# A change to a kernel

A Trainium2 kernel in raw Bass. Each change is traced through the code before it is run; then its result is given, and at the end why.

## The inputs

From the reference program:

~~~python
D_MODEL = 1024
BATCH = 1
SEQ = 256
DEPTH = 2
N_A_LAYERS = DEPTH // 2
N_B_LAYERS = DEPTH - N_A_LAYERS
D_FF = 4 * D_MODEL
NORM_EPS = 1e-6
CHUNK = 128
SGU_WIDTH = D_MODEL
SGU_GROUPS = 8
SGU_GROUP_DIM = SGU_WIDTH // SGU_GROUPS
N_HEADS = 16
N_KV_HEADS = 4
HEADS_PER_GROUP = N_HEADS // N_KV_HEADS
HEAD_DIM = D_MODEL // N_HEADS
CMP_BLOCK = 32
CMP_STRIDE = 16
CMP_HIDDEN = 4 * HEAD_DIM
SEL_BLOCK = 64
N_SELECT = 16
WINDOW = 512
Q_BLOCK = 16
N_BRANCH = 3
FORCE_SCORE = 1e4
DEPTH_2 = 1
GRID_W = 64
CTX_LEN = 256
D_MIX = D_MODEL
GLA_WIDTH = D_MIX // 2
GLA_HEADS = 4
GLA_DV = GLA_WIDTH // GLA_HEADS
GLA_DK = GLA_DV // 2
GLA_QK = GLA_HEADS * GLA_DK
GLA_LOWRANK = 16
GLA_TAU = 16.0
GLA_CHUNK = 64
SC_WIDTH = D_MIX - GLA_WIDTH
D_FF_2 = 2816
EPS = 1e-6
COL_K = 0
COL_V = COL_K + GLA_QK
COL_AF = COL_V + GLA_WIDTH
COL_AB = COL_AF + GLA_LOWRANK
COL_Q = COL_AB + GLA_LOWRANK
COL_OG = COL_Q + GLA_QK
COL_SB = COL_OG + GLA_WIDTH
COL_SC = COL_SB + SC_WIDTH
def setup_inputs(seed=0):
    out = dict(first_inputs(seed))
    for name, value in second_inputs(seed + 1).items():
        if name != "x":
            out[name + "_2"] = value
    return out
def setup_inputs(seed=0):
    import zlib
    import numpy as np
    out = dict(_drawn_inputs(seed))
    spreads = {}
    factors = {'a_ln_b': 3.484,
     'cmp_b1': 5.343,
     'cmp_b2': 3.077,
     'ctx_2': 3.372,
     'b_ada_2': 4.681,
     'g_post_mix_2': 3.356,
     'g_post_ffn_2': 3.361,
     'b_af_2': 5.338,
     'b_ab_2': 5.387,
     'g_head_2': 8.0,
     'b_sc_2': 32.502,
     'b_cf_2': 8.0}
    for name, (base, spread) in spreads.items():
        noise = np.random.default_rng([zlib.crc32(name.encode()), seed]).standard_normal(out[name].shape)
        drawn = base * np.exp(spread * noise) if base else spread * noise
        out[name] = jnp.asarray(drawn.astype(out[name].dtype))
    for name, factor in factors.items():
        out[name] = (out[name] * factor).astype(out[name].dtype)
    return out
~~~

## The kernel

This version passes the check below. Parts that the changes do not touch are left out, as marked.

~~~python
import concourse.bass as bass
from concourse import mybir
F32 = mybir.dt.float32
F32R = mybir.dt.float32r
BF16 = mybir.dt.bfloat16
I8 = mybir.dt.int8
ALU = mybir.AluOpType
ACT = mybir.ActivationFunctionType
AX = mybir.AxisListType
P = 128
T = 256
D = 1024
KT = D // P
EPS = 1e-6
NEG = -1e30
CH = 2048
WARM_LEVEL, WARM_BOUNDARY = 3, 16
RAW = 6
SPL = 3
MIDS = (6, 4, 5)
ADA_BANK = 7
X_BANKS = (4, 5, 0, 1)
CTX_BANKS = (2, 3, 7, 0)
STAGES = ["x", "gmlp", "ffn0", "attn", "ffn1", "gla", "ffn2"]
class Plan:
    def __init__(self):
        self.src, self.kind, self.order = [], [], []
        self.nm, self.na, self.ab, self.um = [], [], [], []
        self.width = []
        self.bank = []
        self.turn = 0
    def restart(self):
        self.turn = 0
    def m(self, src, mids=1, width=CH):
        self.nm.append(len(self.src))
        self.um.append(len(self.bank))
        for _ in range(mids):
            self.bank.append(MIDS[self.turn % 3])
            self.turn += 1
        self.kind.append("M")
        self.order.append(len(self.nm) - 1)
        self.width.append(width)
        self.src.append(src)
        return len(self.nm) - 1
    def a(self, src, b):
        self.na.append(len(self.src))
        self.ab.append(b)
        self.kind.append("A")
        self.order.append(len(self.na) - 1)
        self.src.append(src)
    def last_use(self, bank, before=None):
        n = len(self.bank) if before is None else before
        return max([v + 1 for v in range(n) if self.bank[v] == bank], default=0)
def cols(w, c0, n=256):
    return w.rearrange("(k p) n -> p k n", p=P)[:, :, c0:c0 + n]
def rows(w, r0, n=2):
    return w.rearrange("(k p) n -> p k n", p=P)[:, r0:r0 + n, :]
def build(nc, I, out, upto="ffn2"):
    stage_n = STAGES.index(upto)
    def has(s):
        return stage_n >= STAGES.index(s)
    pl = Plan()
    ada_w = {0: I["ada_w"][0], 1: I["ada_w"][1], 2: I["w_ada_2"][0], "kv": I["kv_ada_w"]}
    BATCH = [(0, 0), (0, 2048), (0, 3072), (1, 0), (0, 5120), ("kv", 0), (1, 2048), (1, 3072), (1, 5120),
             (2, 0), (2, 2048), (2, 3072), (2, 5120)]
    S0, G0A, S0B, S1, G0B, SKV, G1A, S1B, G1B, S2, G2A, S2B, G2B = range(13)
    CTX = 13
# ... lines 68 to 74 stand in the diff
        return sum(CHUNKS[v] for v in range(b + 1) if on_pe(v) == on_pe(b))
    def sums_before(b):
        return sum(not on_pe(v) for v in range(b))
    def ada_load():
        a = len(pl.na)
        b = max(v for v in range(13) if FIRST[v] <= a)
        w, c0 = BATCH[b]
        i = a - FIRST[b]
        w = ada_w[w].rearrange("(k p) n -> p k n", p=P)
        if b in GATES:
            pl.a(w[:, 2 * i:2 * i + 2, c0:c0 + 1024], b)
        else:
            pl.a(w[:, i:i + 1, c0:c0 + 2048], b)
    def ada_loads(n):
        for _ in range(n):
            ada_load()
    ada_loads(8)
# ... lines 92 to 98 stand in the diff
                M_U.append(pl.m(cols(I["a_w_in"][0], 256 * (j - 4))))
            else:
                M_AO.append(pl.m(rows(I["a_w_out"][0], 2 * (j - 8)), 0))
    M_FF = {}
    FF_ADA = {0: [2, 1, 1, 2, 1, 1, 2, 1, 1, 2, 1, 1, 2, 1, 1, 0], 1: [2, 2, 2, 1, 2, 1, 2, 2, 2, 2, 1, 2, 1, 2, 0, 0]}
    FF_ENDS = {0: {6: S1, 9: G0B, 14: SKV}, 1: {1: G1B, 6: S2, 9: G2A, 14: S2B}}
    def ends_at(f, c):
        return FF_ENDS[f].get(c)
    def ffn_loads(f):
        pl.restart()
        win, wout = I["ff_w_in"][f], I["ff_w_out"][f]
        M_FF[f] = pl.m(cols(win, 0))
        pl.m(cols(win, 256))
        for c in range(16):
            pl.m(rows(wout, 2 * c), 0)
            ada_loads(FF_ADA[f][c])
            if c < 14:
                pl.m(cols(win, 256 * (c + 2)))
    if has("ffn0"):
        ffn_loads(0)
    if has("attn"):
        pl.restart()
        kv_cols = lambda j: cols(I["kv_w"], 256 * j)
        M_KC, M_VC, M_KS = [pl.m(kv_cols(j)) for j in (0, 1, 2)]
        late = []
        for src, mids, width in ([(kv_cols(j), 1, CH) for j in (4, 3, 5)] +
                                 [(cols(I["b_w_in"][0], 256 * c), 1, CH) for c in range(4)] +
                                 [(cols(I["b_w_in"][0], 1024, 48), 1, 384)] +
                                 [(rows(I["cmp_w1"][j], 8 * c, 8), 0, CH) for j in range(2) for c in range(2)]):
            ada_loads(1)
            late.append(pl.m(src, mids, width))
        M_KW, M_VS, M_VW, *M_Q = late[:7]
        M_GT, M_CW = late[7], [late[8:10], late[10:12]]
        M_BO = [pl.m(rows(I["b_w_out"][0], 2 * j), 0) for j in range(4)]
    if has("ffn1"):
        ffn_loads(1)
    if has("gla"):
        pl.restart()
        w2 = I["w_in_2"][0]
        M_K2 = pl.m(cols(w2, 0), 2)
        M_V2 = [pl.m(cols(w2, 256 + 256 * j), 2) for j in range(2)]
        M_AL = pl.m(cols(w2, 768, 128), 2, 1024)
        M_Q2 = pl.m(cols(w2, 800))
        M_OG = [pl.m(cols(w2, 1056 + 256 * j)) for j in range(2)]
        M_SC = [pl.m(cols(w2, 2080 + 256 * j)) for j in range(2)]
        M_SX = [pl.m(cols(w2, 2592 + 256 * j)) for j in range(2)]
        M_SB = [pl.m(cols(w2, 1568 + 256 * j)) for j in range(2)]
        WO_ORDER = (2, 3, 0, 1)
        M_WO = [pl.m(rows(I["w_out_2"][0], 2 * j), 0) for j in WO_ORDER]
        ada_loads(4)
        O_BANKS, MS_BANKS = [4, 5], [7, 6]
    if has("ffn2"):
        wup, wdn = I["w_up_2"][0], I["w_down_2"][0]
        CF = wdn.shape[0] // 256
# ... lines 153 to 227 left out
    wT = r("wT", [P, 8, P])
# ... lines 229 to 236 left out
    v_tm = rK("v_tm", [P, 2, D])
# ... lines 238 to 244 left out
    NC, NCP, HD, NG, NH = 15, 16, 64, 4, 16
# ... lines 246 to 321 left out
    ps = [nc.alloc_psum_tensor(f"bank{i}", [P, 512], F32) for i in range(8)]
# ... lines 323 to 340 left out
    BIAS = [C_ADAB + {0: 0, 1: 48, "kv": 96, 2: 112}[w] + c0 // P for w, c0 in BATCH]
    (A_N0, G_N1, A_N2, G_N3, A_KV, A_N4, G_N5, A_N6, G_N7, A_N8, A_N9, G_N10, A_N11, G_N12) = range(14)
    COEFS = {S0: (A_N0, C_NORM[0][0]), G0A: (G_N1, C_NORM[0][1]), S0B: (A_N2, C_NORM[0][2]), G0B: (G_N3, C_NORM[0][3]),
             S1: (A_N4, C_NORM[1][0]), SKV: (A_KV, C_KVN), G1A: (G_N5, C_NORM[1][1]), S1B: (A_N6, C_NORM[1][2]),
             G1B: (G_N7, C_NORM[1][3]), S2: (A_N8, C_PREMIX), CTX: (A_N9, C_PREMIX), G2A: (G_N10, C_POSTMIX),
             S2B: (A_N11, C_PREFFN), G2B: (G_N12, C_POSTFFN)}
# ... lines 347 to 349 left out
    s_vT, s_vec = sem("vec_transposed"), sem("vec_ready")
# ... lines 351 to 357 left out
    s_wsT, s_wTc, s_wT = sem("ws_transposed"), sem("ws_copied"), sem("ws_masked")
    s_mix, s_oa = sem("mixed"), sem("gmlp_out_split")
# ... lines 360 to 383 left out
    U_GMLP, U_FF0, U_ATT, U_FF1, U_GLA, U_FF2 = range(6)
    N_UPD = [0, 1, 2, 3, 4, 5, 6][stage_n]
    GAIN_BANKS = {U_GMLP: (4, 5), U_FF0: (4, 4), U_ATT: (4, 5), U_FF1: (4, 4), U_GLA: (4, 5), U_FF2: (7, 5)}
# ... lines 387 to 406 left out
    with block:
# ... lines 408 to 446 left out
        def _(act):
# ... lines 448 to 455 left out
            act.wait_ge(s_vec, 1)
# ... lines 457 to 480 left out
            def splits(upto_m):
                while split_next[0] < min(upto_m, NM):
                    hi(split_next[0])
                    split_next[0] += 1
# ... lines 485 to 495 left out
            def root_of(sums, tt):
                n_v[0] += 1
                act.wait_ge(s_v, n_v[0])
                act.activation(root[:, tt:tt + 1], sums[:, tt, 1:2], ACT.Sqrt, scale=0.25 / D, bias=sv[:, 0, tt:tt + 1])\
                   .then_inc(s_root, 1)
            def use_roots():
                act.activation(dull[:, :], eps[:, :], ACT.Sqrt)
            def y_squares(u, m):
                for i in range(4):
                    if i < 3:
                        act.wait_ge(s_yb, 3 * u + i + 1)
                    else:
                        act.wait_ge(s_mm, m + 1)
                    act.activation(junk[i], ps[i][:, :], ACT.Square, accum_out=ssy[:, i // 2, i % 2:i % 2 + 1]).then_inc(s_sqy, 1)
                    if i % 2:
                        act.wait_ge(s_sqy, 4 * u + i + 1)
                        root_of(ssy, i // 2)
            def x_squares(u):
                for i in range(4):
                    if u < 0:
                        act.wait_ge(s_x0, 16)
                    else:
                        act.wait_ge(s_x, 4 * u + i + 1)
                    act.activation(junk[i], x[:, i // 2, 512 * (i % 2):512 * (i % 2) + 512], ACT.Square,
                                   accum_out=ssx[:, i // 2, i % 2:i % 2 + 1]).then_inc(s_sqx, 1)
                    if i % 2:
                        act.wait_ge(s_sqx, 4 * (u + 1) + i + 1)
                        root_of(ssx, i // 2)
            def ctx_squares():
                act.wait_ge(s_ctx, 16)
                for i in range(4):
                    act.activation(junk[i], ctx_tm[:, i // 2, 512 * (i % 2):512 * (i % 2) + 512], ACT.Square,
                                   accum_out=ssc[:, i // 2, i % 2:i % 2 + 1]).then_inc(s_sqc, 1)
            def modulate(o, c, shift, transposed, banks=X_BANKS):
                act.wait_ge(s_mod, (S2 if shift == CTX else shift) + 1)
                for kt in range(KT):
                    if kt % 2 == 0:
                        act.wait_ge(transposed[0], transposed[1] + kt // 2 + 1)
                    if o:
                        act.wait_ge(s_h, 8 * (o - 1) + kt + 1)
                    act.activation(t32[:, kt, :], ps[banks[kt // 2]][:, T * (kt % 2):T * (kt % 2) + T], ACT.Identity,
                                   scale=coef[:, c, kt:kt + 1], bias=mod[:, shift, kt:kt + 1])\
                       .then_inc(s_t, 1)
            act.wait_ge(s_const, 5)
            x_squares(-1)
            ada_row(S0)
            splits(3)
            modulate(0, A_N0, S0, (s_xT, 0))
            if has("gmlp"):
                for j in range(4):
                    m = M_V[j]
                    act.wait_ge(s_mm, m + 1)
                    act.activation(v_tm[:, :, 256 * j:256 * j + 256], ps[pl.bank[pl.um[m]]][:, :].rearrange("p (t n) -> p t n", t=2),
                                   ACT.Gelu_apprx_tanh).then_inc(s_mid, 1)
                    splits(m + 4)
                for j in range(4):
                    m = M_U[j]
                    act.wait_ge(s_mm, m + 1)
                    act.activation(u_fm[:, 2 * j:2 * j + 2, :], ps[pl.bank[pl.um[m]]][:, :].rearrange("p (k t) -> p k t", t=T),
                                   ACT.Gelu_apprx_tanh).then_inc(s_mid, 1)
                    splits(m + 4)
# ... lines 557 to 563 stand in the diff
                gain_row(U_GMLP, 1)
                splits(M_AO[3] + 3)
                ada_row(S0B)
                y_squares(U_GMLP, M_AO[3])
            def ffn(f, u):
                m0, c0 = M_FF[f], 16 * f
                u0 = pl.um[m0]
                def epi(c):
                    m = m0 + (2 * c - 1 if c else 0)
                    act.wait_ge(s_mm, m + 1)
                    if c0 + c > 0:
                        act.wait_ge(s_fh, c0 + c)
                        act.wait_ge(s_fsq, c0 + c)
                    act.activation(fr[:, :], ps[pl.bank[u0 + c]][:, :], ACT.Relu).then_inc(s_mid, 1)
                    act.wait_ge(s_mid, u0 + c + 1)
                    if c0 + c > 0:
                        act.wait_ge(s_fact, c0 + c)
                    act.activation(fm[:, :], fr[:, :], ACT.Square).then_inc(s_fsq, 1)
                for c in range(16):
                    epi(c)
                    if c == 15:
                        gain_row(u, 0)
                    splits(m0 + 2 * c + 4)
                    if ends_at(f, c - 1) is not None:
                        ada_row(ends_at(f, c - 1))
                    if c == 4 and f == 1 and has("gla"):
                        ctx_squares()
                    if c == 6 and f == 1 and has("gla"):
                        n_v[0] += 1
                        act.wait_ge(s_v, n_v[0])
                        act.activation(root[:, :], sv[:, 0, :], ACT.Sqrt).then_inc(s_root, 1)
                gain_row(u, 1)
                y_squares(u, m0 + 31)
            if has("ffn0"):
                x_squares(U_GMLP)
                modulate(1, A_N2, S0B, (s_xT, 4))
                splits(M_FF[0] + 3)
                ffn(0, U_FF0)
            if has("attn"):
                x_squares(U_FF0)
                act.dma_start(w2k[:, :, 0:HD], I["cmp_w2"][0].rearrange("(k p) n -> p k n", p=P)).then_inc(s_aw, 16)
                act.dma_start(w2k[:, :, HD:P], I["cmp_w2"][0].rearrange("(k p) n -> p k n", p=P)).then_inc(s_aw, 16)
                act.dma_start(w2v[:, :, :], I["cmp_w2"][1].rearrange("(k p) n -> p k n", p=P)).then_inc(s_aw, 16)
                act.dma_start(b2k[0:HD, :], I["cmp_b2"][0].rearrange("(p a) -> p a", a=1)).then_inc(s_aw, 16)
                act.dma_start(b2k[HD:P, :], I["cmp_b2"][0].rearrange("(p a) -> p a", a=1)).then_inc(s_aw, 16)
                act.dma_start(b2v[:, :], I["cmp_b2"][1:2].broadcast_to([NCP, HD])).then_inc(s_aw, 16)
                modulate(2, A_KV, SKV, (s_xT, 8))
                splits(M_KC + 3)
                modulate(3, A_N4, S1, (s_xT, 8))
                def mid_of(m):
                    return ps[pl.bank[pl.um[m]]]
                def evac(m, dst, view):
                    act.wait_ge(s_mm, m + 1)
                    act.activation(dst, view(mid_of(m)), ACT.Copy).then_inc(s_mid, 1)
                two = lambda b: b[:, :].rearrange("p (k t) -> p k t", k=2)
# ... lines 619 to 650 left out
                for j in range(2):
                    act.wait_ge(s_htT, j + 1)
                    for nt in range(2):
                        act.activation(hid[:, j, nt, :], ps[2 + j][:, WIN * nt:WIN * nt + WIN], ACT.Gelu_apprx_tanh,
                                       bias=vec[:, C_B1 + 2 * j + nt:C_B1 + 2 * j + nt + 1]).then_inc(s_hid, 1)
                def exps(h):
                    hb = h % 2
                    act.wait_ge(s_nb, h + 1)
                    for qt in range(2):
                        for br in range(3):
                            c = 3 * qt + br
                            p_ = pp[:, hb, part(qt, br)]
                            ins = act.activation(p_, p_, ACT.Exp, bias=nb[:, hb, c:c + 1], scale=HD ** -0.5,
# ... lines 664 to 698 left out
            if has("gla"):
# ... lines 700 to 705 left out
                modulate(5, A_N8, S2, (s_xT, 16))
# ... lines 707 to 734 left out
                for b in range(4):
                    act.activation(lt[b], lt[b], ACT.Ln, bias=one1[:, 0:1], scale=1.0).then_inc(s_la, 1)
# ... lines 737 to 755 left out
                for j in range(2):
                    ins = act.activation(qi[:, 2 + j, :], bx[:, 2 + j, :], ACT.Exp, bias=tot[:, j:j + 1], scale=-1.0 / 16)
# ... lines 758 to 767 left out
                for b in range(2):
                    act.activation(n4[:, 2 * b:2 * b + 2, :], two(ps[MS_BANKS[b]]), ACT.Ln, bias=eps[:, 0:1], scale=D / P)\
# ... lines 770 to 776 left out
                ada_row(G2B)
                y_squares(U_GLA, M_WO[3])
            if has("ffn2"):
# ... lines 780 to 782 left out
                def conv_epi(c):
# ... lines 784 to 789 left out
                    for k in range(2):
                        b_, w_ = C_BCF + 2 * c + k, C_WCF + 22 * 4 + 2 * c + k
                        ins = act.activation(cvt[:, k, :], bank[:, T * k:T * k + T], ACT.Identity,
                                             bias=vec[:, b_:b_ + 1], scale=vec[:, w_:w_ + 1])
# ... lines 794 to 809 left out
        def _(dve):
# ... lines 811 to 823 left out
            def mac(a):
# ... lines 825 to 835 left out
                c0 = 0 if b < S2 else 8
                if b in GATES:
                    w0, w1 = (raw[:, n % RAW, 1024 * k:1024 * k + 1024] for k in range(2))
                    s0, s1 = (csil[:, c0 + 2 * i + k:c0 + 2 * i + k + 1] for k in range(2))
                    if i:
                        link(dve.scalar_tensor_tensor(out=to[:, :], in0=w0, scalar=s0, in1=to[:, :], op0=ALU.mult, op1=ALU.add))
                    else:
                        link(dve.tensor_scalar(to[:, :], w0, s0, None, ALU.mult))
                    ins = dve.scalar_tensor_tensor(out=to[:, :], in0=w1, scalar=s1, in1=to[:, :], op0=ALU.mult, op1=ALU.add)
                else:
                    w, s = raw[:, n % RAW, :], csil[:, c0 + i:c0 + i + 1]
                    if i:
                        ins = dve.scalar_tensor_tensor(out=to[:, :], in0=w, scalar=s, in1=to[:, :], op0=ALU.mult, op1=ALU.add)
# ... lines 849 to 852 left out
            def splits(upto_m):
                while split_next[0] < min(upto_m, NM):
                    n = next_load[0]
                    if pl.kind[n] == "M":
                        lo(pl.order[n])
                        split_next[0] += 1
                    elif not on_pe(pl.ab[pl.order[n]]):
                        mac(pl.order[n])
                    next_load[0] += 1
            n_v = [0]
            def first_half(sums, tt):
                n_v[0] += 1
                dve.tensor_scalar(sv[:, 0, tt:tt + 1], sums[:, tt, 0:1], 0.25 / D, 0.25 * EPS, ALU.mult, ALU.add).then_inc(s_v, 1)
                dve.wait_ge(s_v, n_v[0])
            def rsqrt(sums, tt):
                t = slice(tt, tt + 1)
                v, q, r = sv[:, 1, t], sv[:, 2, t], root[:, t]
                link(dve.scalar_tensor_tensor(out=v, in0=sums[:, tt, 1:2], scalar=0.25 / D, in1=sv[:, 0, t], op0=ALU.mult, op1=ALU.add))
                dve.wait_ge(s_root, n_v[0])
                link(dve.scalar_tensor_tensor(out=q, in0=r, scalar=r, in1=v, op0=ALU.mult, op1=ALU.add))
                link(dve.reciprocal(q, q))
                return r, q
            def update_x(u):
                dve.wait_ge(s_gain, 2 * u + 2)
                for tt in range(2):
# ... lines 878 to 888 left out
                    for half in range(2):
                        dve.wait_ge(s_tmp, 4 * u + 2 * tt + half + 1)
                        x_ = x[:, tt, 512 * half:512 * half + 512]
                        dve.tensor_tensor(x_, x_, tmp[:, half, :], ALU.add).then_inc(s_x, 1)
# ... lines 893 to 913 left out
            def gain_diag(u, c):
                if u:
                    dve.wait_ge(s_x, 4 * u)
                d_ = tmp[:, :, :].rearrange("p a (k n) -> p (a k) n", n=P)
                dve.tensor_tensor(d_, ident[:, :].rearrange("p (a n) -> p a n", a=1).broadcast_to([P, KT, P]),
                                  coef[:, c, :].rearrange("p (k a) -> p k a", a=1).broadcast_to([P, KT, P]), ALU.mult).then_inc(s_diag, 1)
            def coefs(b):
                c, g = COEFS[b]
                if b in GATES:
                    return dve.tensor_tensor(coef[:, c, :], mod[:, b, 0:8], vec[:, g:g + 8], ALU.mult)
                return dve.scalar_tensor_tensor(out=coef[:, c, :], in0=mod[:, b, 8:16], scalar=1.0, in1=vec[:, g:g + 8],
                                                op0=ALU.add, op1=ALU.mult)
            def mods(b):
                dve.wait_ge(s_col, b + 1)
                n = 8 if b in GATES else 16
                grid = lambda a: a.rearrange("p (g n) -> p g n", n=4)
                bias = grid(vec[:, BIAS[b]:BIAS[b] + n])
                if b == S2:
                    dve.tensor_tensor(grid(mod[:, CTX, 0:n]), ada_sums(b, 1), bias, ALU.add)
                dve.tensor_tensor(grid(mod[:, b, 0:n]), ada_sums(b), bias, ALU.add).then_inc(s_read, 1)
                dve.wait_ge(s_read, b + 1)
                if b == S2:
                    coefs(CTX)
                coefs(b).then_inc(s_mod, 1)
                dve.wait_ge(s_mod, b + 1)
            def vectors(i):
                dve.wait_ge(s_vT, i + 1)
                dve.tensor_copy(vec[:, V0[i]:V0[i + 1]], ps[2 + i % 2][:, 0:NV[i]]).then_inc(s_vec, 1)
            vectors(0)
            dve.wait_ge(s_const, 5)
            marks = ident[:, :].rearrange("p (g r) -> p g r", r=32)
            dve.tensor_copy(sel4[:, :].rearrange("p (g c) -> p g c", c=2), marks[:, :, 0:2])
            dve.tensor_tensor(sel2[:, :], marks[:, 0:2, 0], marks[:, 2:4, 0], ALU.add).then_inc(s_sel, 1)
            dve.wait_ge(s_cpad0, 1)
            dve.wait_ge(s_sg, 1)
            dve.tensor_copy(cpad[:, 0, :, 0], csil[:, 0:8]).then_inc(s_cp, 1)
            dve.tensor_copy(cpad[:, 1, :, 0], csil[:, 8:16]).then_inc(s_cp, 1)
            dve.tensor_copy(cpad[:, 1, :, 1], csil[:, 16:24]).then_inc(s_cp, 1)
            norm_x(0)
            for i in range(1, 6):
                vectors(i)
            dve.wait_ge(s_vec, 6)
            splits(1)
            mods(S0)
            split_h(0, hh, hl)
            splits(3)
            if has("gmlp"):
                for j in range(8):
                    splits(min(j + 4, 8))
                    if j == 3:
                        for b in range(2):
                            dve.wait_ge(s_wsT, b + 1)
                            dve.tensor_copy(wT[:, 4 * b:4 * b + 4, :], ps[b][:, :].rearrange("p (g t) -> p g t", g=4)).then_inc(s_wTc, 1)
                    if j == 4:
                        dve.wait_ge(s_mid, pl.um[M_V[3]] + 1)
                        dve.wait_ge(s_gm, 64)
                        for tt in range(2):
                            for f in range(2):
                                link(dve.bn_stats(bst[:, tt, f, :], v_tm[:, tt, 512 * f:512 * f + 512]))
                        link(dve.bn_aggr(mv[:, 0, :], bst[:, 0, :, :]))
# ... lines 974 to 979 stand in the diff
                link(dve.scalar_tensor_tensor(out=lr[:, 2, :], in0=lr[:, 3, :], scalar=1.5, in1=lr[:, 1, :], op0=ALU.add, op1=ALU.mult))
                for tt in range(2):
                    link(dve.tensor_scalar(v_tm[:, tt, :], v_tm[:, tt, :], mv[:, tt, 0:1], lr[:, 2, tt:tt + 1], ALU.subtract, ALU.mult))
# ... lines 983 to 990 stand in the diff
                for b in range(4):
                    dve.wait_ge(s_mix, b + 1)
# ... lines 993 to 999 stand in the diff
                dve.wait_ge(s_oa, 4)
                splits(M_AO[3] + 3)
                update_x(U_GMLP)
            def ffn(f, u, gain_of):
                m0, c0 = M_FF[f], 16 * f
                mid0 = pl.um[m0]
                def epi(c):
                    dve.wait_ge(s_mid, mid0 + c + 1)
                    if c >= 3:
                        dve.wait_ge(s_mm, m0 + 2 * (c - 3) + 3)
                    dve.tensor_tensor(fhi[:, c % 3, :], fr[:, :], fr[:, :], ALU.mult).then_inc(s_fh, 1)
                    dve.wait_ge(s_fh, c0 + c + 1)
                    dve.wait_ge(s_fsq, c0 + c + 1)
                    dve.tensor_tensor(flo[:, c % 3, :], fm[:, :], fhi[:, c % 3, :], ALU.subtract).then_inc(s_fact, 1)
                for c in range(16):
                    epi(c)
                    splits(m0 + 2 * c + 4)
                    if ends_at(f, c - 1) is not None and c < 15:
                        mods(ends_at(f, c - 1))
                    if c == 5 and f == 1 and has("gla"):
                        dve.wait_ge(s_sqc, 4)
                        link(dve.tensor_scalar(sv[:, 1, :], ssc[:, :, 0], 0.25 / D, 0.25 * EPS, ALU.mult, ALU.add))
                        link(dve.scalar_tensor_tensor(out=sv[:, 1, :], in0=ssc[:, :, 1], scalar=0.25 / D, in1=sv[:, 1, :],
                                                      op0=ALU.mult, op1=ALU.add))
                        n_v[0] += 1
                        dve.tensor_copy(sv[:, 0, :], sv[:, 1, :]).then_inc(s_v, 1)
                    if c == 7 and f == 1 and has("gla"):
                        dve.wait_ge(s_root, n_v[0])
                        link(dve.tensor_tensor(sv[:, 2, :], root[:, :], root[:, :], ALU.mult))
                        link(dve.tensor_tensor(sv[:, 2, :], sv[:, 2, :], sv[:, 1, :], ALU.add))
                        link(dve.reciprocal(sv[:, 2, :], sv[:, 2, :]))
                        for tt in range(2):
                            dve.tensor_scalar(ctx_tm[:, tt, :], ctx_tm[:, tt, :], root[:, tt:tt + 1], sv[:, 2, tt:tt + 1], ALU.mult, ALU.mult).then_inc(s_cn, 1)
                    if c == 12:
                        gain_diag(u, gain_of)
                update_x(u)
            if has("ffn0"):
                norm_x(1)
                mods(S0B)
                split_h(1, hh, hl)
                splits(M_FF[0] + 3)
                ffn(0, U_FF0, G_N3)
            if has("attn"):
                norm_x(2)
                mods(SKV)
                split_h(2, gh, gl)
                splits(M_KC + 3)
                split_h(3, hh, hl)
                splits(M_VW + 1)
                def compress(j):
                    dve.wait_ge(s_bsh[j], 64)
                    if j:
                        dve.wait_ge(s_mm, M_CW[0][1] + 1)
                    for half in range(2):
# ... lines 1054 to 1056 left out
                        link(dve.tensor_tensor(blk[:, 8 * half:8 * half + 8, :, :], src, pos, ALU.add))
# ... lines 1058 to 1067 left out
                link(dve.tensor_scalar(gate[:, :, :], gate[:, :, :], 1.0, None, ALU.add))
# ... lines 1069 to 1076 left out
                dve.tensor_scalar(kc[:, :, 0:NC], ps[0][:, 0:60].rearrange("p (g c) -> p g c", g=NG), b2k[:, 0:1], None, ALU.add)\
                   .then_inc(s_kv, 1)
                bias = b2v[0:NC, :].rearrange("p (a n) -> p a n", a=1).broadcast_to([NC, NG, HD])
                dve.tensor_tensor(vcs[0:NC, :, :], ps[1][0:NC, 0:256].rearrange("p (g n) -> p g n", g=NG), bias, ALU.add)\
# ... lines 1081 to 1083 left out
                def scores_out(h):
# ... lines 1085 to 1088 left out
                    for qt in range(2):
                        for br in range(3):
                            mask = cmm[:, qt, :] if br == 0 else cmask[:, P * (1 - qt):T]
                            c = 3 * qt + br
                            ins = dve.tensor_tensor_reduce(pp[:, hb, part(qt, br)], score_psum(qt, br), mask, 1.0, -3e38,
                                                           ALU.add, ALU.max, mx[:, hb, c:c + 1])
# ... lines 1095 to 1097 left out
                def gated(h):
                    hb = h % 2
                    dve.wait_ge(s_exp, h + 1)
                    for qt in range(2):
                        p_ = pp[:, hb, part(qt, 0)]
                        ins = dve.tensor_tensor_reduce(p_, p_, cm01[:, qt, :], 1.0, 1e-30, ALU.mult, ALU.add,
# ... lines 1104 to 1118 left out
                mods(G1A)
                for h in range(NH):
# ... lines 1121 to 1134 left out
                    if h == 2:
                        mods(S1B)
# ... lines 1137 to 1142 left out
                gain_diag(U_ATT, G_N5)
# ... lines 1144 to 1150 left out
            if has("gla"):
                norm_x(4)
                mods(S2B)
# ... lines 1154 to 1168 left out
                for j in range(4):
                    n = T if j < 2 else T - 1
                    ins = dve.tensor_tensor_scan(bx[:, j, T - n:T], one1[:, 0:n], gx[:, j, 0:n], 0.0, ALU.mult, ALU.add)
                link(ins)
                link(dve.tensor_tensor(tot[:, :], bx[:, 2:4, T - 1], gx[:, 2:4, T - 1], ALU.add))
# ... lines 1174 to 1189 left out
                for k in range(4):
                    ins = dve.tensor_scalar(sct[:, k, :], ct[:, k, :], tap(1, k), vec[:, C_BSC + k:C_BSC + k + 1], ALU.mult, ALU.add)
                link(ins)
                for w, to, frm in ((0, slice(1, 64), slice(0, 63)), (2, slice(0, 63), slice(1, 64))):
                    for k in range(4):
                        ins = dve.scalar_tensor_tensor(out=row(sct, k)[:, :, to], in0=row(ct, k)[:, :, frm], scalar=tap(w, k),
                                                       in1=row(sct, k)[:, :, to], op0=ALU.mult, op1=ALU.add)
# ... lines 1197 to 1233 left out
                for b in range(2):
                    q = slice(2 * b, 2 * b + 2)
                    dve.wait_ge(s_l4, b + 1)
                    link(dve.tensor_scalar(v4[:, q, :], ps[MS_BANKS[b]][:, :].rearrange("p (k t) -> p k t", k=2), D / P, EPS, ALU.mult, ALU.add))
# ... lines 1238 to 1240 left out
                link(dve.scalar_tensor_tensor(out=r4[:, :, :], in0=n4[:, :, :], scalar=1.5, in1=r4[:, :, :], op0=ALU.add, op1=ALU.mult))
# ... lines 1242 to 1248 left out
                gain_diag(U_GLA, G_N10)
                splits(M_WO[3] + 3)
                update_x(U_GLA)
            if has("ffn2"):
                norm_x(5)
                split_h(7, hh, hl)
                mods(G2B)
# ... lines 1256 to 1258 left out
                def conv_epi(c):
                    dve.wait_ge(s_ue, c + 1)
                    for n, (dr, dc) in enumerate(TAPS):
                        to = (slice(max(0, -dr), HROW - max(0, dr)), slice(max(0, -dc), WROW - max(0, dc)))
                        frm = (slice(max(0, dr), HROW - max(0, -dr)), slice(max(0, dc), WROW - max(0, -dc)))
                        for k in range(2):
# ... lines 1265 to 1267 left out
                            ins = dve.scalar_tensor_tensor(out=y, in0=grid(ut)[:, frm[0], frm[1]], scalar=vec[:, w_:w_ + 1], in1=y,
                                                           op0=ALU.mult, op1=ALU.add)
# ... lines 1270 to 1286 left out
                for c in range(CF):
                    conv_epi(c)
                    if c == CF - 3:
                        gain_diag(U_FF2, G_N12)
                update_x(U_FF2)
        @block.tensor
        def _(pe):
            def ada_bank_free(b):
                if b:
                    pe.wait_ge(s_read, b)
            def ada_chunk(a):
                b = pl.ab[a]
                i, c = a - FIRST[b], 0 if b < S2 else 1
                full(pe, pl.na[a])
                if i == 0:
                    ada_bank_free(b)
# ... lines 1303 to 1308 left out
            def ada_chunks(n):
                for a in range(chunks[0], chunks[0] + n):
                    if on_pe(pl.ab[a]):
                        ada_chunk(a)
                chunks[0] += n
            def ada_sum(b):
                if not on_pe(b):
                    pe.wait_ge(s_mac, engine_count(b))
                    ada_bank_free(b)
                    for g in range(2 if b in GATES else 4):
                        mm = pe.matmul(ps[ADA_BANK][32 * g:32 * g + 32, :], one32[:, :], acc[b in GATES][:, 512 * g:512 * g + 512],
                                       start=True, stop=True)
                    mm.then_inc(s_sum, 1)
            def ada_cols(b):
                pe.wait_ge(s_row, b + 1)
                sel, w = (sel4[:, :], 8) if b not in GATES else (sel2[:, :] if on_pe(b) else sel4[:, 0:4:2], 2)
                for n in range(4):
                    mm = pe.matmul(ps[ADA_BANK][:, w * n:w * n + w], stage[:, P * n:P * n + P], sel, start=True, stop=True)
                mm.then_inc(s_col, 1)
# ... lines 1328 to 1335 left out
            def x_transposes(e):
                for tt in range(2):
                    for kt in range(KT):
                        if kt % 4 == 0:
                            pe.wait_ge(s_xn, 4 * e + 2 * tt + kt // 4 + 1)
                        c0 = T * (kt % 2) + P * tt
                        mm = pe.transpose(ps[X_BANKS[kt // 2]][:, c0:c0 + P], xn[:, tt, kt * P:kt * P + P], ident[:, :])
                        if tt and kt % 2:
                            mm.then_inc(s_xT, 1)
            def ctx_transposes(b):
                for kt in (2 * b, 2 * b + 1):
                    for tt in range(2):
                        c0 = T * (kt % 2) + P * tt
                        mm = pe.transpose(ps[CTX_BANKS[b]][:, c0:c0 + P], ctx_tm[:, tt, kt * P:kt * P + P], ident[:, :])
# ... lines 1350 to 1432 left out
                                    mm = pe.matmul(y, s, w, start=False, stop=False, skip_group_check=True)
                            if t + half < 2:
                                mm.then_inc(s_yb, 1)
                return mm
            def h_rows(k0):
                return (lambda k, s: hh[:, k0 + k, s]), (lambda k, s: hl[:, k0 + k, s])
            def ffn(f, o, u):
                m0, c0 = M_FF[f], 16 * f
                u0 = pl.um[m0]
                def ff_in(c, o=None):
                    linear_mid(m0 + (2 * c - 1 if c else 0), hh, hl, o=o)
                def ff_out(c):
                    m = m0 + (2 * c + 2 if c < 15 else 31)
                    pe.wait_ge(s_fact, c0 + c + 1)
                    at_ = lambda b: (lambda k, s: b[:, c % 3, T * k + s.start:T * k + s.stop])
                    rows_onto_y(m, at_(fhi), at_(flo), last=c == 15).then_inc(s_mm, 1)
                keep_warm(WARM_BOUNDARY, 6)
                x_transposes(2 * f + 1)
                ff_in(0, o=o)
                open_y()
                for c in range(16):
                    if c < 15:
                        ff_in(c + 1)
                    if ends_at(f, c - 1) is not None and c < 15:
                        ada_cols(ends_at(f, c - 1))
                    if c == 14:
                        pe.wait_ge(s_mid, u0 + 14)
                        gain_row(u, 0)
                    if c == 15:
                        gain_row(u, 1)
                    ff_out(c)
                    ada_chunks(FF_ADA[f][c])
                    if ends_at(f, c) is not None:
                        ada_sum(ends_at(f, c))
                ada_cols(ends_at(f, 14))
            def vectors(i):
                if i >= 2:
                    pe.wait_ge(s_vec, i - 1)
                pe.transpose(ps[2 + i % 2][:, 0:NV[i]], vrow[0:NV[i], i, :], ident[0:NV[i], 0:NV[i]]).then_inc(s_vT, 1)
            pe.wait_ge(s_const, 5)
            pe.wait_ge(s_crow, 16 * 5)
            vectors(0)
            pe.wait_ge(s_cp, 3)
            pe.wait_ge(s_sel, 1)
            pe.wait_ge(s_cpad0, 2)
            for a in range(3):
                ada_chunk(a)
            pe.wait_ge(s_vrow, 16 * 15)
            for i in range(1, 6):
                vectors(i)
            x_transposes(0)
            for a in range(3, 8):
                ada_chunk(a)
            chunks[0] = 8
# ... lines 1487 to 1492 stand in the diff
                    for q in range(4):
# ... lines 1494 to 1522 stand in the diff
                ffn(0, 1, U_FF0)
            if has("attn"):
                keep_warm(WARM_BOUNDARY, 6)
                x_transposes(2)
                linear_mid(M_KC, gh, gl, o=2)
                for m, t in ((M_VC, 2), (M_KS, 4)):
                    pe.wait_ge(s_t, 8 * 3 + t)
                    linear_mid(m, gh, gl)
                linear_mid(M_KW, gh, gl)
                for m in (M_VS, M_VW):
                    linear_mid(m, gh, gl, tm=True)
                pe.wait_ge(s_h, 8 * 4)
                for j in range(4):
                    linear_mid(M_Q[j], hh, hl)
                linear_mid(M_GT, hh, hl, tm=True)
                for j in range(2):
                    pe.wait_ge(s_blk, j + 1)
                    for c in range(2):
                        m = M_CW[j][c]
                        split_ready(m)
                        wh, wl = w_of(m)
                        for i in range(8):
                            k = (8 * c + i) * WIN
                            ah, al = bw[:, k:k + P], bw[:, 16 * WIN + k:16 * WIN + k + P]
                            pe.matmul(ps[j][:, 0:T], ah, wh[:, i, :], start=c == 0 and i == 0, stop=False)
                            pe.matmul(ps[j][:, 0:T], ah, wl[:, i, :], start=False, stop=False)
                            mm = pe.matmul(ps[j][:, 0:T], al, wh[:, i, :], start=False, stop=c == 1 and i == 7)
                        mm.then_inc(s_mm, 1)
                for j in range(2):
                    pe.wait_ge(s_ht, j + 1)
                    for nt in range(2):
                        mm = pe.transpose(ps[2 + j][:, WIN * nt:WIN * nt + WIN], ht[:, j, P * nt:P * nt + P], ident[0:WIN, 0:WIN])
                    mm.then_inc(s_htT, 1)
                pe.wait_ge(s_hid, 4)
                pe.wait_ge(s_aw, 96)
                for nt in range(2):
                    pe.matmul(ps[0][:, 0:60], w2k[:, nt, :], hid[:, 0, nt, :], start=nt == 0, stop=nt == 1)
                for g in range(NG):
                    for nt in range(2):
                        mm = pe.matmul(ps[1][0:NC, HD * g:HD * g + HD], hid[:, 1, nt, NC * g:NC * g + NC], w2v[:, nt, :],
                                       start=nt == 0, stop=nt == 1)
                mm.then_inc(s_w2, 1)
                pe.wait_ge(s_mid, pl.um[M_GT] + 1)
                keep_warm(4, 4)
                pe.wait_ge(s_kv, 2)
                pe.wait_ge(s_kcp, 128)
                def scores(h):
                    if h:
                        pe.wait_ge(s_Sev, h)
                    b, g = slice(64 * (h % 2), 64 * (h % 2) + 64), h // 4
                    for qt in range(2):
                        q = qT[b, h // 2, P * qt:P * qt + P]
                        nk = P * (qt + 1)
                        pe.matmul(ps[qt][:, 0:NCP + nk], q, kc[b, g, 0:NCP + nk], start=True, stop=True)
# ... lines 1577 to 1609 left out
                ada_sum(G1A)
                scores(0)
                scores(1)
                ada_cols(G1A)
                for h in range(NH):
                    pe.wait_ge(s_Sev, min(h + 2, NH))
                    if h == 2:
                        ada_cols(S1B)
# ... lines 1618 to 1621 left out
                    if h == 0:
                        ada_sum(S1B)
# ... lines 1624 to 1632 left out
            if has("gla"):
# ... lines 1634 to 1637 left out
                ada_bank_free(G2B)
# ... lines 1639 to 1736 left out
                for j in range(4):
                    if j == 2:
                        pe.wait_ge(s_gs, 1)
                    if j == 3:
                        gain_row(U_GLA, 0)
                        gain_row(U_GLA, 1)
                        ada_sum(G2B)
                    rows_onto_y(M_WO[j], *h_rows(2 * WO_ORDER[j]), last=j == 3).then_inc(s_mm, 1)
                    if j == 2:
                        ada_chunks(4)
                ada_cols(G2B)
            if has("ffn2"):
# ... lines 1749 to 1763 left out
                for c in range(CF):
                    if c + 1 < CF:
                        if c:
                            pe.wait_ge(s_ue, c)
                        else:
                            ada_bank_free(G2B + 1)
# ... lines 1770 to 1780 left out
        def _(pool):
# ... lines 1782 to 1796 left out
            if has("gmlp"):
                pool.wait_ge(s_wTc, 2)
                pool.affine_select(out=wT[:, :, :], in_=wT[:, :, :], compare_op=ALU.is_ge, fill=0.0, base=0,
# ... lines 1800 to 1868 left out
~~~

## The check

Each version is built for the chip and then run in the instruction-level simulator with its race detector on. The run must end, and the outputs must be finite and agree with the reference within bounds. A version can fail by a data race, a semaphore race, a deadlock, NaN or inf, wrong values, a read of memory that it has not written, or a refusal by the build. The simulator fills memory that was never written with NaN and refuses most reads of bytes that still belong to an earlier tile.

## Change 1, to the kernel above

~~~diff
--- before.py
+++ after.py
@@ -68,7 +68,7 @@
     GATES = (G0A, G0B, G1A, G1B, G2A, G2B)
     CHUNKS = [4 if b in GATES else 8 for b in range(13)]
     FIRST = [sum(CHUNKS[:b]) for b in range(14)]
-    PE_BATCHES = (S0, S2, G2B)
+    PE_BATCHES = (S0, G0A, S0B, S2, G2B)
     def on_pe(b):
         return b in PE_BATCHES
     def engine_count(b):
@@ -92,7 +92,7 @@
     if has("gmlp"):
         M_V, M_U, M_AO = [], [], []
         for j in range(12):
-            ada_loads([0, 0, 1, 1, 1, 1, 2, 2, 2, 2, 0, 0][j])
+            ada_loads([0, 0, 1, 1, 1, 1, 0, 0, 4, 2, 2, 0][j])
             if j < 4:
                 M_V.append(pl.m(cols(I["a_w_in"][0], 1024 + 256 * j)))
             elif j < 8:
@@ -557,7 +557,7 @@
                     if j == 0:
                         act.wait_ge(s_lv, 1)
                         act.activation(lr[:, 1, :], lr[:, 0, :], ACT.Sqrt).then_inc(s_lr, 1)
-                    if j == 2:
+                    if j == 1:
                         ada_row(G0A)
                 use_roots()
                 gain_row(U_GMLP, 0)
@@ -974,6 +974,8 @@
                         link(dve.bn_aggr(mv[:, 1, :], bst[:, 1, :, :]))
                         link(dve.tensor_scalar(lr[:, 2, :], mv[:, :, 1], EPS, None, ALU.add))
                         dve.reciprocal(lr[:, 0, :], lr[:, 2, :]).then_inc(s_lv, 1)
+                mods(G0A)
+                gain_diag(U_GMLP, G_N1)
                 dve.wait_ge(s_lr, 1)
                 link(dve.tensor_tensor(lr[:, 3, :], lr[:, 1, :], lr[:, 1, :], ALU.mult))
                 link(dve.scalar_tensor_tensor(out=lr[:, 3, :], in0=lr[:, 3, :], scalar=-0.5, in1=lr[:, 2, :], op0=ALU.mult, op1=ALU.mult))
@@ -983,8 +985,6 @@
                 for tt in range(2):
                     link(dve.tensor_tensor(v_tm[:, tt, :], v_tm[:, tt, :], lng[:, :], ALU.mult))
                     dve.tensor_tensor(v_tm[:, tt, :], v_tm[:, tt, :], lnb[:, :], ALU.add).then_inc(s_vn, 1)
-                mods(G0A)
-                gain_diag(U_GMLP, G_N1)
                 dve.wait_ge(s_h, 8)
                 dve.wait_ge(s_mid, pl.um[M_U[3]] + 1)
                 dve.wait_ge(s_mm, M_U[3] + 1)
@@ -993,7 +993,7 @@
                     bias = bs_b[:, 2 * b:2 * b + 2, :].rearrange("p g (a t) -> p g a t", a=1).broadcast_to([P, 2, 2, P])
                     q = slice(2 * b, 2 * b + 2)
                     link(dve.tensor_tensor(t32[:, q, :].rearrange("p g (a t) -> p g a t", a=2),
-                                           ps[4 + b][:, :].rearrange("p (g a t) -> p g a t", g=2, a=2), bias, ALU.add))
+                                           ps[4 + b % 3][:, :].rearrange("p (g a t) -> p g a t", g=2, a=2), bias, ALU.add))
                     link(dve.tensor_tensor(h32[:, q, :], t32[:, q, :], u_fm[:, q, :], ALU.mult))
                     link(dve.tensor_copy(hh[:, q, :], h32[:, q, :]))
                     dve.tensor_tensor(hl[:, q, :], h32[:, q, :], hh[:, q, :], ALU.subtract).then_inc(s_oa, 1)
@@ -1487,6 +1487,8 @@
             ada_cols(S0)
             if has("gmlp"):
                 for j in range(4):
+                    if j >= 2:
+                        ada_chunks(1)
                     linear_mid(M_V[j], hh, hl, tm=True, o=0 if j == 0 else None)
                 pe.wait_ge(s_gm, 64)
                 for b in range(2):
@@ -1494,29 +1496,35 @@
                         mm = pe.transpose(ps[b][:, q * P:q * P + P], ws[:, 4 * b + q, :], ident[:, :])
                     mm.then_inc(s_wsT, 1)
                 for j in range(4):
+                    if j < 2:
+                        ada_chunks(1)
                     linear_mid(M_U[j], hh, hl)
                     if j == 2:
-                        ada_sum(G0A)
-                ada_cols(G0A)
+                        ada_cols(G0A)
+                def mix(b):
+                    for g in (2 * b, 2 * b + 1):
+                        for tt in range(2):
+                            c0 = (g % 2) * T + tt * P
+                            mm = pe.matmul(ps[4 + b % 3][:, c0:c0 + P], v_tm[:, tt, g * P:g * P + P], wT[:, g, :], start=True, stop=True)
+                    mm.then_inc(s_mix, 1)
                 pe.wait_ge(s_wT, 1)
                 pe.wait_ge(s_vn, 2)
                 pe.wait_ge(s_mid, pl.um[M_U[3]] + 1)
-                ada_bank_free(G0A + 1)
-                for b in range(4):
-                    for g in (2 * b, 2 * b + 1):
-                        for tt in range(2):
-                            c0 = (g % 2) * T + tt * P
-                            mm = pe.matmul(ps[4 + b][:, c0:c0 + P], v_tm[:, tt, g * P:g * P + P], wT[:, g, :], start=True, stop=True)
-                    mm.then_inc(s_mix, 1)
-                pe.wait_ge(s_vec, 6)
+                for b in range(3):
+                    mix(b)
+                pe.wait_ge(s_wTc, 2)
                 open_y()
+                ada_chunks(4)
                 for j in range(4):
                     pe.wait_ge(s_oa, j + 1)
+                    if j == 0:
+                        mix(3)
                     if j == 3:
                         gain_row(U_GMLP, 0)
                         gain_row(U_GMLP, 1)
-                        ada_sum(S0B)
                     rows_onto_y(M_AO[j], *h_rows(2 * j), last=j == 3).then_inc(s_mm, 1)
+                    if j < 2:
+                        ada_chunks(2)
                 ada_cols(S0B)
                 chunks[0] = FIRST[S1]
             if has("ffn0"):
~~~

### Trace

1. Hunks in order.
- `PE_BATCHES` gains G0A (1) and S0B (2). This touches `on_pe`, `engine_count`, `sums_before`, bank 7 and `acc`.
- The load list for j=6..11 becomes 0,0,4,2,2,0 (raw ring).
- ACT `ada_row(G0A)` moves from j==2 to j==1 (s_row, stage).
- DVE `mods(G0A)` and `gain_diag` move ahead of `wait_ge(s_lr, 1)` (s_col, s_read, s_mod, s_diag, tmp).
- DVE reads `ps[4 + b % 3]`.
- PE gets chunks around V and U, `ada_cols(G0A)` after U2, `mix(3)` into bank 4 after s_oa≥1, s_wTc in place of s_vec, and S0B chunks at 4+2+2. Two `ada_sum` calls and the `ada_bank_free(G0A + 1)` go.

2. Chunk counts. CHUNKS starts 8,4,8, so FIRST is 0,8,12,20. The new load list sums to 12, covering a8..a19. PE runs a8 and a9 before V2 and V3, a10 and a11 before U0 and U1, then 4, 2 and 2, which are a12..a15, a16-17 and a18-19. `chunks[0]` reaches 20 = FIRST[S1] before the assignment. No chunk is lost or doubled.

3. Load positions: a0..7=0..7, V0=8, V1=9, a8=10, V2=11, a9=12, V3=13, a10=14, U0=15, a11=16, U1=17, U2=18, U3=19, a12..15=20..23, AO0=24, a16-17=25-26, AO1=27, a18-19=28-29, AO2=30, AO3=31, FF 32 and 33. With RAW=6, load n reuses the slot of n-6. PE consumes in exactly this order. The loader's release lines are left out.

4. Can ACT reach `ada_row(G0A)` at j==1? It first does `splits(m + 4)` with m=5, so hi(8), the AO0 weights at load 24. Load 24 needs slot 18 (U2) split by both engines. ACT split m=6 and 7 earlier, and DVE's `splits(min(j + 4, 8))` reaches m=7 by j=4. Loads 20..23 need 14..17, which are a10, U0, a11 and U1; PE runs a10 and a11 before U1. A split buffer for m=8 reuses that of m=5, and s_mm for U1 was just awaited. DVE's lo(7) needs only U0 finished. ACT gets there, and all four gate chunks precede the U1 matmul in PE order.

5. PE then waits for s_row≥2 in `ada_cols(G0A)` after U2. ACT's row copy depends on nothing later than U1, so no cycle forms. s_col reaches 2, and DVE's moved `mods(G0A)` is released. DVE had already issued s_lv, so ACT's j==0 wait is not caught behind the move. After mods, `wait_ge(s_lr, 1)` is already attainable.

6. Are gate sums from PE combined correctly? A gate load holds two k rows of 1024, so four 512-wide pieces. `sel2` is `marks[:, 0:2, 0] + marks[:, 2:4, 0]`: rows 0+64 and 32+96, adding the two k halves for each column half. `ada_cols` picks `sel2` when `on_pe(b)` with w=2. G2B already travels this branch; G0A differs by c=0, whose column is `cpad[:, 0, :, 0]`, written before s_cp reaches 3, which PE awaits. S0B takes sel4 and w=8 like S0. The matmul lines of `ada_chunk` are left out.

7. Bank 7. a8 has i==0 and waits s_read≥1, after mods(S0). a12 waits s_read≥2, set when DVE has read the G0A columns. Mix no longer touches bank 7, so the removed `ada_bank_free(G0A + 1)` has no duty left. `ada_cols(S0B)` waits s_row≥3, hence after ACT has read the sums. The next occupant, S1, waits s_read≥3.

8. Mix banks. Mids turn 6,4,5,6,4,5,6,4; the s_mid wait for U3 covers all three banks. mix(0..2) write 4,5,6. mix(3) writes 4 after s_oa≥1, and that increment comes after the linked read of bank 4 by DVE. DVE's fourth read is `4 + 3 % 3` = 4, guarded by s_mix≥4. Gain rows use banks 4 and 5 at j==3, after s_oa≥4. A PSUM collision is ordered away in each case.

9. Does delaying mix(3) close a circle? DVE has no split between b=0 and b=3; lo(8) comes only after s_oa≥4. If PE needed AO0 before mix(3), it would hang. In the code `mix(3)` stands before `rows_onto_y`. Before it PE needs only open_y and a12..a15 at loads 20..23, whose slots 14..17 are free, plus s_read≥2, already done. s_oa≥1 needs mix(0). So mix(3) issues and DVE finishes its loop.

10. Afterwards DVE runs `splits(14)`: lo(8); lo(9) at load 27, slot 21=a13, freed; lo(10) at load 30, slot 24, freed by hi(8) and lo(8), with loads 28 and 29 on slots 22 and 23. PE does AO0, a16, a17, which releases 25 and 26 for loads 31 and 32. lo(11) needs AO0's matmuls, lo(12) AO1's, lo(13) AO2's. ACT's `splits(11)` after U3 stops at hi(10), which waits for lo(8) on DVE; DVE does not wait for ACT in that stretch. PE then has hi(10) for AO2. AO3 needs hi(11), reached after ACT's two gain rows, which PE issues before AO3. ACT's `ada_row(S0B)` follows a19. No loop.

11. Removed `wait_ge(s_vec, 6)` before open_y over banks 0..3. Banks 2 and 3 held the vector transposes. DVE itself waits `s_vec, 6` before mods(S0), and PE waits s_vn≥2, which DVE signals later; the reads are complete by then. Banks 0 and 1 hold ws transposes read before s_wTc≥2, awaited directly. Ordered.

12. DVE macs. `splits` skips both batches through `not on_pe(...)`. `ada_sum(S1)` awaits `engine_count` = 8 macs, with earlier DVE batches now none. s_sum numbering follows `sums_before`. Whether `mac` names an older batch before overwriting acc lies in lines left out.

13. tmp earlier: `gain_diag` with u=0 has no wait, and tmp is otherwise written in update_x. coef G_N1 is fenced by s_mod≥2 inside mods. Whether tmp shares bytes with lng, lnb or another live buffer depends on allocation lines that are left out.

14. Weighing. The printed waits close order, counts, selectors and ring slots. The riskiest access is mix(3) into bank 4, closed by `pe.wait_ge(s_oa, j + 1)` at j=0, with its placement ahead of AO0 preventing a hang. Residual risk sits in the unseen overlay of tmp and the unseen mac, row and loader lines. The forecast is a pass.

Verdict before the run: it passes the check (chance of passing: 82 in 100).

### Result

The version deadlocked.

~~~text
DeadlockException: Deadlock detected!
simulate(): machine quiescent with 41 timeline(s) still parked — deadlock:
  Core 0: PE waits for ACT, ACT waits for SP, SP waits for PE.
  Core 0: PE is stuck at I-5222 (Matmult, kernel.py:1508): mid_evacuated (
~~~

## Trying a fix

Line 1508 is the matmul in `mix`; PE waits there on `mid_evacuated`, the wait for U3's evacuation. The rest of the message is cut. After U2, before evacuating U3, ACT calls `splits(m + 4)` with m=6, which includes hi(9), AO1. The new load list puts AO1 at load 27. With RAW=6 its slot is that of load 21, a13. SP therefore waits for PE to use a13, but the change put `ada_chunks(4)` behind the three mixes. ACT needs SP, SP needs PE, PE needs ACT. Steps 4 and 10 checked hi(8) and hi(10), not hi(9). With ACT's look-ahead and the load order left as they are, PE has to run a12 and a13 before waiting for U3. Moving all four chunks ahead of the mix waits does so, keeps their order, and also frees a14 and a15 early.

~~~diff
--- before.py
+++ after.py
@@ -1508,4 +1508,5 @@
                             mm = pe.matmul(ps[4 + b % 3][:, c0:c0 + P], v_tm[:, tt, g * P:g * P + P], wT[:, g, :], start=True, stop=True)
                     mm.then_inc(s_mix, 1)
+                ada_chunks(4)
                 pe.wait_ge(s_wT, 1)
                 pe.wait_ge(s_vn, 2)
@@ -1515,5 +1516,4 @@
                 pe.wait_ge(s_wTc, 2)
                 open_y()
-                ada_chunks(4)
                 for j in range(4):
                     pe.wait_ge(s_oa, j + 1)
~~~

Loads 20 to 23 reuse slots 14 to 17, already finished. a12 needs s_read≥2, from DVE's `mods(G0A)`, which needs PE's columns after U2 but nothing of U3. Then load 27 arrives, ACT passes hi(9) and evacuates U3. hi(10) stands behind that evacuation and needs only lo(8) besides. Counts and bank order stay as they were. The left-out `tmp` placement and row lines may still hide a second fault. Chance of passing: 84 in 100.

The patched version passed the check.

The run confirms that running the first four S0B chunks before the mix waits breaks the circle; it was not on a chip. The lines of the loader and of `hi` are left out; that loads are issued in order, each into slot `n % RAW`, is inferred from `raw[:, n % RAW, :]` and agrees with the circle in the message. "SP therefore waits for PE to use a13" skips load 26, which needs the slot of a12 first. "But nothing of U3" holds for U3's matmuls and their evacuation; `splits(min(j + 4, 8))` still has DVE split U3's weights before `mods(G0A)`, and that split needs only U0's matmuls and load 19. The patch is a cure: it moves the chunks and adds no wait. `ada_chunks(2)` before the waits and two after `open_y()` would also do by the ring count, untested.

## Why change 1 failed

The deciding rule comes from the code: each engine runs its stream in order, and the ring has six slots, so a look-ahead split must not need a slot whose release waits, directly or through other engines, for an increment that the splitting engine makes only after that split. In the original kernel AO1 was load 29, on the slot of U3, and DVE consumed G0A and S0B. The same waits would hang a chip.

The trace in hindsight. Step 10 went wrong: "ACT's `splits(11)` after U3 stops at hi(10)". It assumed that ACT had passed U2, and never ran the trip m=6. Step 4 ran only m=5, where `hi(8)` at load 24 is harmless. Step 10 even wrote "load 27, slot 21=a13, freed", but for DVE, which asks later.

The table in step 3 and the printed order would have settled it: `splits(m + 4)` at j==2 precedes the Gelu of j==3, while on PE `ada_chunks(4)` followed `pe.wait_ge(s_mid, pl.um[M_U[3]] + 1)`.

Step 9 listed what PE needs before `mix(3)` and left out that mix(0) itself needs U3's s_mid, so its conclusion that mix(3) issues was false. "No loop" in step 10 falls with it, and so do the claim in step 14 that the printed waits close order and ring slots, and its pass.

To carry over. When the order of ring entries changes, or the place where one is freed, run every trip of each look-ahead such as `splits(m + 4)`. For each, check that the slots of its load and of the loads before it can be freed without an increment that the same engine makes only after the look-ahead.
